# A change to a kernel

A Trainium2 kernel in raw Bass. Each change is traced through the code before it is run; then its result is given, and at the end why.

## The inputs

From the reference program:

~~~python
D_MODEL = 1024
BATCH = 1
SEQ = 1024
DEPTH = 1
GLA_HEADS = 4
GLA_DK = D_MODEL // 16
GLA_DV = D_MODEL // 8
GLA_RANK = 16
GLA_GATE_NORM = 16.0
ML_HEADS = 4
ML_DK = D_MODEL // 16
ML_DV = D_MODEL // 8
ML_CONV = 4
S5_GROUP = 16
S5_WIDTH = D_MODEL // 2
S5_GROUPS = S5_WIDTH // S5_GROUP
S5_STATE = 64
S5_DT_MIN = 0.001
S5_DT_MAX = 0.1
CHUNK = 64
FFN_HIDDEN = ((8 * D_MODEL + 767) // 768) * 256
N_BRANCH = 3
RMS_EPS = 1e-6
IN_SIZES = (
    GLA_HEADS * GLA_DK,
    GLA_HEADS * GLA_DK,
    GLA_HEADS * GLA_DV,
    GLA_RANK,
    GLA_HEADS * GLA_DV,
    ML_HEADS * ML_DK,
    ML_HEADS * ML_DK,
    ML_HEADS * ML_DV,
    ML_HEADS,
    ML_HEADS,
    ML_HEADS * ML_DV,
    S5_WIDTH,
    N_BRANCH * D_MODEL,
)
IN_DIM = sum(IN_SIZES)
DEPTH_2 = 2
MEM_LEN = 256
HEAD_DIM = 64
N_MIX_HEADS = D_MODEL // HEAD_DIM
N_MEM_HEADS = 4
N_TOK_HEADS = N_MIX_HEADS - N_MEM_HEADS
TOK_WIDTH = N_TOK_HEADS * HEAD_DIM
MEM_WIDTH = N_MEM_HEADS * HEAD_DIM
Q_LORA = 384
def setup_inputs(seed=0):
    out = dict(first_inputs(seed))
    for name, value in second_inputs(seed + 1).items():
        if name != "x":
            out[name + "_2"] = value
    return out
def setup_inputs(seed=0):
    import zlib
    import numpy as np
    out = dict(_drawn_inputs(seed))
    spreads = {}
    factors = {'ml_conv_b': 6.677,
     'ml_i_b': 7.322,
     's5_lam_re': 200.0,
     's5_glu_b': 8.0,
     'branch_gate_b': 8.0,
     'mla_q_norm_2': 8.0,
     'mla_kv_norm_2': 8.0,
     'lru_conv_b_2': 20.096,
     'lru_b_rgate_2': 64.0,
     'lru_b_igate_2': 56.961,
     'ln_g_2': 40.268,
     'ln_b_2': 21.52}
    for name, (base, spread) in spreads.items():
        noise = np.random.default_rng([zlib.crc32(name.encode()), seed]).standard_normal(out[name].shape)
        drawn = base * np.exp(spread * noise) if base else spread * noise
        out[name] = jnp.asarray(drawn.astype(out[name].dtype))
    for name, factor in factors.items():
        out[name] = (out[name] * factor).astype(out[name].dtype)
    return out
~~~

## The kernel

This version passes the check below. Parts that the changes do not touch are left out, as marked.

~~~python
import math
from contextlib import ExitStack
import numpy as np
import concourse.bass as bass
from concourse import mybir
F32 = mybir.dt.float32
F32R = mybir.dt.float32r
I32 = mybir.dt.int32
BF16 = mybir.dt.bfloat16
ACT = mybir.ActivationFunctionType
ALU = mybir.AluOpType
AX = mybir.AxisListType
P = 128
D = 1024
T = 1024
DT = D // P
HALF = 512
CH = T // P
RING = 4
RAW = 2
ADA_RING = 6
ADA_SLOTS = 48
ADA_EARLY = 16
SBUF_LO, SBUF_HI = 16512, 229344
SLOT = 8
# ... lines 26 to 32 left out
MEM = 256
# ... lines 34 to 41 left out
    at = 0
# ... lines 43 to 51 left out
NVEC = _columns()
CONST = {}
def _constants():
    at = 0
# ... lines 56 to 60 left out
NCONST = _constants()
class Count:
    def __init__(self, sem, n=0):
        self.sem, self.n = sem, n
# ... lines 65 to 82 left out
class Part:
    def __init__(self, sp=None, pe=None, act=None, dve=None, pool=None):
        self.sp, self.pe, self.act, self.dve, self.pool = sp, pe, act, dve, pool
        self.left = ()
# ... lines 87 to 92 left out
        at = next(first[2], None)
# ... lines 94 to 102 left out
def build(nc, a):
    ctx = ExitStack()
    with ctx:
        names = {}
        spans = []
        def sb_in(scope, name, shape, dt=F32, high=False):
            names[name] = names.get(name, 0) + 1
            name = f"{name}_sb{names[name]}"
            size = -(-int(np.prod(shape[1:])) * 4 // 32) * 32
            edges = sorted(spans)
            holes = list(zip([SBUF_LO] + [e for _, e in edges], [b for b, _ in edges] + [SBUF_HI]))
            fits = [(lo, hi) for lo, hi in holes if hi - lo >= size]
            assert fits, (name, size, holes)
            at = (fits[-1][1] - size) // 32 * 32 if high else fits[0][0]
            span = (at, at + size)
            spans.append(span)
            scope.callback(spans.remove, span)
            return nc.alloc_sbuf_tensor_at(name, shape, dt, offset=at)
        def sb_over(name, shape, dt, at):
            return nc.alloc_sbuf_tensor_at(name, shape, dt, offset=at)
# ... lines 123 to 128 left out
        def split_in(scope, name, n, cols=T, high=False):
# ... lines 130 to 135 left out
        def over(counts):
            for count, times in counts:
                spare.append(Count(count.sem, count.n + times))
        ps = ctx.enter_context(nc.psum_tensor("ps", [P, 8, HALF], F32))
        pair = [ps[:, 2 * p:2 * p + 2, :].rearrange("p a n -> p (a n)") for p in range(4)]
        raw_w = sb("raw_w", [P, RAW, SLOT * P])
        w_hi = sb("w_hi", [P, RING, SLOT, P], F32R)
        w_lo = sb("w_lo", [P, RING, SLOT, P], F32R)
        vec = sb("vec", [P, NVEC])
        cst = sb("cst", [P, NCONST])
# ... lines 146 to 155 left out
        w_full = [sem(f"w_full{s}") for s in range(RAW)]
        w_rounded = sem("w_rounded")
        w_split = sem("w_split")
# ... lines 159 to 161 left out
        ada_full = [sem(f"ada_full{s}") for s in range(ADA_RING)]
# ... lines 163 to 165 left out
        loaded = sem("loaded")
# ... lines 167 to 176 left out
        def feed_raw(sp, i, s0, per_body):
            for sl in range(per_body):
# ... lines 179 to 181 left out
                sp.wait_ge(w_split.sem, at_turn(i, per_body, n + 1))
                src = a["w"][n + RAW] if i is None else a["w"][i * per_body + n + RAW]
                sp.dma_start(raw_w[:, n % RAW], src).then_inc(w_full[n % RAW].sem, 16)
        def round_slot(act, i, n, per_body):
            if i is None and n >= n_slots:
                return
            act.wait_ge(w_full[n % RAW].sem, at_turn(i, 16 * per_body // RAW, 16 * (n // RAW + 1)))
            nc.scalar.activation(w_hi[:, n % RING].rearrange("p t m -> p (t m)"), raw_w[:, n % RAW], ACT.Copy
                                 ).then_inc(w_rounded.sem, 1)
        def rest_of_slot(pool, i, n, per_body):
# ... lines 192 to 195 left out
            nc.gpsimd.tensor_tensor(w_lo[:, n % RING].rearrange("p t m -> p (t m)"), raw_w[:, n % RAW], flat_hi,
                                    ALU.subtract).then_inc(w_split.sem, 1)
# ... lines 198 to 204 left out
        def linear(nm, kt, rhs, plan, emit, own=None, ntok=T, split_to=None, aside=None,
# ... lines 206 to 235 left out
            with nc.Block() as block:
# ... lines 237 to 245 left out
                def _(pe):
                    def body(i):
                        for u in range(U):
# ... lines 249 to 257 left out
                            for k in range(kt):
                                t = u * ktp + k
                                n = s0 + t // SLOT
                                if t % SLOT == 0:
                                    pe.wait_ge(w_split.sem, at_turn(i, slots, n + 1))
# ... lines 263 to 345 left out
        def token_major(chunks, cols, kt, lhs, dest, aside=None, aside_act=None):
# ... lines 347 to 350 left out
            with nc.Block() as block:
# ... lines 352 to 355 left out
                def _(pe):
                    for k in range(kt):
                        n = s0 + k // per
                        if k % per == 0:
                            pe.wait_ge(w_split.sem, n + 1)
# ... lines 361 to 394 left out
        def refill():
            slots = list(left)
            left.clear()
            def on_sp(sp):
                for n in slots:
                    yield 4.0
                    if n + RAW < n_slots:
                        sp.wait_ge(w_split.sem, n + 1)
                        sp.dma_start(raw_w[:, n % RAW], a["w"][n + RAW]).then_inc(w_full[n % RAW].sem, 16)
# ... lines 404 to 453 left out
        def prefetch(s0, slots, released):
            def program(sp):
                for sl in range(slots):
# ... lines 457 to 460 left out
                    sp.wait_ge(w_split.sem, n + 1)
                    sp.dma_start(raw_w[:, n % RAW], a["w"][n + RAW]).then_inc(w_full[n % RAW].sem, 16)
            return program
        bank_free = {}
        PAIRS = ((4, 5), (6, 7))
# ... lines 466 to 472 left out
        def dense(at, nm, kt, rhs, plan, emit, banks, pace=1.0, store=None, jobs=None, needs=None, due=None,
# ... lines 474 to 480 left out
            starts, now = [], at
            for u, hs, k in order:
                if due:
                    now = max(now, due[hs[-1]])
# ... lines 485 to 515 left out
            done = [max(freed[(u, h)] for h in range(2)) for u in range(nm)]
# ... lines 517 to 520 left out
            def on_pe(pe):
                there = set()
                for i, (u, hs, k) in enumerate(order):
# ... lines 524 to 528 left out
                    if first_use[slot_of(u, k)] == i:
                        pe.wait_ge(w_split.sem, n + 1)
# ... lines 531 to 568 left out
            def stores(sp):
                for u in range(nm):
                    yield time_of[job_at[last_job[u]]] + 1.5
                    sp.wait_ge(free[plan[u]].sem, done[u])
                    sp.dma_start(store[1](u), boxes[u][0]).then_inc(boxes[u][1], 16)
            def on_sp(sp):
                return ordered(fetch(sp), stores(sp)) if store else fetch(sp)
# ... lines 576 to 583 left out
        def dense_tokens(at, lhs, dest, banks, pace=1.0, store=None):
# ... lines 585 to 597 left out
            def on_pe(pe):
                for c, (b, before, *_) in enumerate(jobs):
                    for k in range(DT):
# ... lines 601 to 604 left out
                        if c == 0 and k % 2 == 0:
                            pe.wait_ge(w_split.sem, n + 1)
# ... lines 607 to 643 left out
            def on_sp(sp):
                return ordered(fetch(sp), stores(sp)) if store else fetch(sp)
# ... lines 646 to 651 left out
        def statistic(at, total, ready, banks, width, dg, st, root=True):
# ... lines 653 to 660 left out
            def on_pe(pe):
                yield at
                for wait in ready:
# ... lines 664 to 696 left out
            part.done = (half_spread.sem, tt)
            return part
        tokens = lambda h: slice(h * HALF, (h + 1) * HALF)
        LATE_HALVES = [(u, (0, 1)) for u in range(4)] + [(u, (h,)) for h in range(2) for u in range(4, 8)]
        EARLY_HALVES = [(u, (h,)) for h in range(2) for u in range(4)]
        def split_block(n, src, parts, mul=None, func=None):
# ... lines 703 to 732 left out
        def load(dst, src):
            with nc.Block() as block:
                @block.sync
                def _(sp):
                    sp.dma_start(dst, src).then_inc(loaded.sem, 16)
                    loaded.n += 16
                    sp.wait_ge(loaded.sem, loaded.n)
# ... lines 740 to 751 left out
        mem_k_out = nc.dram_tensor("mem_k_out", (2, 65, MEM_HEADS, MEM), F32, kind="Internal").ap()
        mem_v_out = nc.dram_tensor("mem_v_out", (2, P, MEM // P, MEM_HEADS, P), F32, kind="Internal").ap()
        kv_written = sem("mem_kv_written")
        wide_scope = ctx.enter_context(ExitStack())
        act0_wide = sb_in(wide_scope, "ada_silu", [P, DT, 32], high=True)
        own_row = sb_in(wide_scope, "ada_own_row", [P, 32], high=True)
        x0_scope = ctx.enter_context(ExitStack())
        x0 = sb_in(x0_scope, "x0", [P, DT, T], high=True)
        h_scope = ctx.enter_context(ExitStack())
        H = split_in(h_scope, "h", DT)
        h_lo_at = spans[-1][0]
        strip_of = lambda s: slice(32 * s, 32 * s + 32)
# ... lines 764 to 770 left out
        def pick_group(g, pick, bank, picked, link):
# ... lines 772 to 774 left out
            link(nc.vector.tensor_reduce(mod[:, 4 * g:4 * g + 4], pick, AX.X, ALU.add))
# ... lines 776 to 781 left out
        from_h = moving(H)
# ... lines 783 to 789 left out
        assert spans[-1][1] - q_at == 4 * ADA_RING * 2 * HALF
        with ExitStack() as scope:
            ada_w = sb_over("ada_w", [P, ADA_RING, 2, HALF], F32, q_at)
            pick = sb_in(scope, "ada_pick", [P, 4, 32])
            sq = sb_in(scope, "norm1_sq", [P, 2, HALF])
            total = sb_in(scope, "norm1_total", [P, T])
            dg = sb_in(scope, "norm1_diag", [P, 2, HALF // P, P])
            st = sb_in(scope, "norm1_stat", [P, 2, 2, HALF // P])
            silu_s, wide_s, picked, fold_s, ada_done = (sem("ada_silu"), sem("ada_wide"), sem("ada_picked"),
                                                        sem("ada_folded"), sem("ada_done"))
            x_s = [sem(f"x0_loaded{i}") for i in range(4)]
# ... lines 801 to 824 stand in the diff
                            pe.wait_ge(picked.sem, n // 4 - 1)
                        pe.wait_ge(ada_full[n % ADA_RING].sem, 16 * (n // ADA_RING + 1))
                        modulate(n, ada_w[:, n % ADA_RING], n // 4 % 2, ada_done)
                def on_act(act, link):
# ... lines 829 to 835 stand in the diff
                    yield 0.2
                    dve.wait_ge(silu_s.sem, 1)
                    link(nc.vector.tensor_reduce(own_row[:], ident.rearrange("p (s i) -> p i s", i=32), AX.X, ALU.add))
# ... lines 839 to 845 stand in the diff
                    folded([(0, ("pre1_w", 8))], link)
# ... lines 847 to 879 stand in the diff
                        if t >= 3:
                            act.wait_ge(acc_s.sem, n - 2)
                        elif h and t:
                            act.wait_ge(acc_s.sem, 7)
                        nc.scalar.activation(sq[:, t % 2] if t else total[:, tokens(h)], x0[:, t, tokens(h)], ACT.Square
                                             ).then_inc(sq_s.sem, 1)
# ... lines 886 to 898 stand in the diff
                    for t in range(10):
                        yield A + 1.2 * t
                        n = 8 * h + t
                        if t < 8:
                            if t == 0:
                                dve.wait_ge(*ready)
                                dve.wait_ge(fold_s.sem, 1)
                            nc.vector.scalar_tensor_tensor(x0[:, t, cols], x0[:, t, cols], fold[:, t:t + 1], ps[:, bank],
                                                           ALU.mult, ALU.mult).then_inc(scaled_s.sem, 1)
                        if t >= 2 and t % 2 == 0:
                            dve.wait_ge(hi_s.sem, n - 1)
                            if n == 2:
                                dve.wait_ge(kv_t.sem, 8)
                            nc.vector.scalar_tensor_tensor(H[1][:, t - 2, cols], x0[:, t - 2, cols], mod[:, t - 2:t - 1],
                                                           H[0][:, t - 2, cols].bitcast(F32), ALU.add, ALU.subtract
                                                           ).then_inc(lo_dve_s.sem, 1)
                def on_act(act, link):
                    for t in range(8):
                        yield A + 1.2 * t + 0.8
                        n = 8 * h + t
                        act.wait_ge(scaled_s.sem, n + 1)
                        if t % 2 == 0:
                            nc.scalar.activation(H[0][:, t, cols], x0[:, t, cols], ACT.Identity, bias=mod[:, t:t + 1]
                                                 ).then_inc(hi_s.sem, 1)
                        else:
                            nc.scalar.activation(x0[:, t, cols], x0[:, t, cols], ACT.Identity, bias=mod[:, t:t + 1]
                                                 ).then_inc(biased_s.sem, 1)
                            act.wait_ge(biased_s.sem, n // 2 + 1)
                            nc.scalar.activation(H[0][:, t, cols], x0[:, t, cols], ACT.Copy).then_inc(hi_s.sem, 1)
                def on_pool(pool, link):
                    for t in range(1, 8, 2):
                        yield A + 1.2 * t + 2.2
                        n = 8 * h + t
                        if n == 1:
                            pool.wait_ge(kv_t.sem, 8)
                        pool.wait_ge(hi_s.sem, n + 1)
                        nc.gpsimd.tensor_tensor(H[1][:, t, cols], x0[:, t, cols], H[0][:, t, cols].bitcast(F32),
                                                ALU.subtract).then_inc(lo_pool_s.sem, 1)
                return Part(None, None, on_act, on_dve, on_pool)
            memT = sb_over("mem_in", [P, DT, MEM], F32, h_lo_at)
            MT = (sb_over("mem_parts_hi", [P, DT, MEM], F32R, h_lo_at + 8 * T),
                  sb_over("mem_parts_lo", [P, DT, MEM], F32R, h_lo_at + 16 * T))
            km = [sb_in(scope, f"mem_k{layer}", [65, MEM_HEADS, MEM]) for layer in range(2)]
            vm = [sb_in(scope, f"mem_v{layer}", [P, MEM // P, MEM_HEADS, P]) for layer in range(2)]
            mem_s, mem_hi, mem_lo, one_s = sem("mem_loaded"), sem("mem_hi"), sem("mem_lo"), sem("mem_ones")
# ... lines 944 to 965 stand in the diff
                            for k in range(DT):
                                if n == 0:
                                    pe.wait_ge(mem_lo.sem, k + 1)
                                mm = three((w_hi[:, n % RING, k], w_lo[:, n % RING, k]), [tuple(x[:, k] for x in MT)],
                                           [ps[:, 4 + m, 0:MEM]], k == 0, k == DT - 1)
# ... lines 971 to 977 stand in the diff
                                wide = [w[:, n % RING].rearrange("p t m -> p (t m)")[:, lo:lo + MEM] for w in (w_hi, w_lo)]
                                for c in range(2):
                                    if layer and k == 0:
                                        pe.wait_ge(v_taken.sem, c + 1)
                                    mm = three(tuple(x[:, k, c * P:(c + 1) * P] for x in MT), [wide],
                                               [ps[:, 6 + c, 0:MEM]], k == 0, k == DT - 1)
# ... lines 984 to 1007 stand in the diff
                        nc.vector.memset(km[layer][64:65], 1.0)
                        link(nc.vector.memset(vm[layer][:], 1.0))
# ... lines 1010 to 1021 stand in the diff
                                src = ps[:, 6 + c, 0:MEM].rearrange("p (a b d) -> p a b d", b=2, d=64)[:, :, par]
                                ins = nc.vector.tensor_copy(vm[layer][:, c, par::2, 64 * par:64 * par + 64], src)
                            ins.then_inc(v_taken.sem, 1)
# ... lines 1025 to 1033 stand in the diff
            stream["slot"] += 8
            def there(k, h):
                waits = [((lo_pool_s if k % 2 else lo_dve_s).sem, 4 * h + k // 2 + 1)]
                return waits + ([(k_taken.sem, 4), (v_taken.sem, 4)] if k == 0 and h == 0 else [])
            def emit(e, link, m, cols, tile, src):
                if m < 2:
                    return nc.scalar.activation(q[:, m, cols], src, ACT.Copy, scale=DK ** -0.5)
# ... lines 1041 to 1049 stand in the diff
            over([(silu_s, 1), (wide_s, 1), (picked, ADA_EARLY // 4), (fold_s, 1), (sq_s, 16), (acc_s, 14), (scaled_s, 16),
                  (biased_s, 8), (hi_s, 16), (lo_dve_s, 8), (lo_pool_s, 8), (ada_done, ADA_EARLY),
                  *((x, 16) for x in x_s)])
        x0_scope.close()
        def late_modulation(scope, at, pace):
            slots = sb_in(scope, "ada_late", [P, 2, 2, HALF])
            pick = sb_in(scope, "ada_late_pick", [P, 4, 32])
            full = [sem_again(f"ada_late{j}") for j in range(2)]
            done, picked = sem_again("ada_late_done"), sem_again("ada_late_picked")
            n_late = ADA_SLOTS - ADA_EARLY
            L = lambda n: at + pace * n
            def on_sp(sp):
                for n in range(n_late):
                    yield L(n - 2) + 0.6
                    if n >= 2:
                        sp.wait_ge(*done.at(n - 1))
                    sp.dma_start(slots[:, n % 2].rearrange("p k m -> p (k m)"), a["ada"][ADA_EARLY + n]
                                 ).then_inc(full[n % 2].sem, 16)
            def on_pe(pe):
                for n in range(n_late):
# ... lines 1070 to 1073 left out
                    modulate(n, slots[:, n % 2], n // 4 % 2, done)
            def on_dve(dve, link):
                for g in range(n_late // 4):
                    yield L(4 * g + 3) + 1.2
                    dve.wait_ge(*done.at(4 * g + 4))
                    pick_group(g + ADA_EARLY // 4, pick[:], g % 2, (picked, picked.n + g + 1), link)
                link(nc.vector.tensor_tensor(mod[:, 16:48], mod[:, 16:48], V("ada_b", 16, 32), ALU.add))
                folded(enumerate([("post1_w", 16), ("pre2_w", 32), ("post2_w", 40)], 1), link)
            part = Part(on_sp, on_pe, None, on_dve)
            part.used = [*((f, 16 * n_late // 2) for f in full), (done, n_late), (picked, n_late // 4)]
# ... lines 1084 to 1117 left out
        gates_out = [nc.dram_tensor(f"gates_out{b}", (P, DT, T), F32, kind="Internal").ap() for b in range(3)]
# ... lines 1119 to 1122 left out
        def gate_to_memory(at, b, outbox, banks, pace, keep=0):
# ... lines 1124 to 1129 left out
        def merge_part(at, n, b, parts, scope, outbox, banks, pace=1.0, split_to=None, jobs=None, needs=None, keep=1):
# ... lines 1131 to 1183 left out
        with ExitStack() as s2:
# ... lines 1185 to 1190 left out
            def constants(sp):
                yield -20.0
                sp.dma_start(a2[:], a["gla_a2"]).then_inc(loaded.sem, 16)
                sp.dma_start(masks[:], a["masks"]).then_inc(loaded.sem, 16)
# ... lines 1195 to 1208 left out
            def scores():
                def on_pe(pe):
# ... lines 1211 to 1227 left out
                    pe.wait_ge(loaded.sem, loaded.n)
# ... lines 1229 to 1283 left out
                def on_dve(dve, link):
# ... lines 1285 to 1319 left out
                    for lev in range(8):
# ... lines 1321 to 1325 left out
                        for c4 in quads:
                            if lev:
                                yield begin_ + 1.6 + 2.0 * c4
                                if lev == 1 and c4 == 0:
                                    dve.wait_ge(loaded.sem, loaded.n)
# ... lines 1331 to 1531 left out
        with ExitStack() as s2:
# ... lines 1533 to 1567 left out
            def convolution():
# ... lines 1569 to 1588 left out
                def on_sp(sp):
                    for m, (out, box, *_) in enumerate(conv_places):
                        yield times[m] + 9.5
                        sp.wait_ge(silu_s.sem, m + 1)
                        sp.dma_start(ml_qk_out[:, m], out).then_inc(box, 16)
# ... lines 1594 to 1603 left out
            def ready(pe):
# ... lines 1605 to 1622 left out
        with ExitStack() as scope:
# ... lines 1624 to 1639 left out
            S = sb_in(scope, "s5_state", [P, 2, 4, P])
# ... lines 1641 to 1657 left out
            def states():
                def on_sp(sp):
                    yield -2.0
                    sp.dma_start(b_raw, a["s5_b"]).then_inc(in_s.sem, 16)
                    sp.dma_start(cT[:], a["s5_c"]).then_inc(in_s.sem, 16)
                    yield -1.0
                    for wait in u_written:
                        sp.wait_ge(*wait)
                    sp.dma_start(u_[:], s5_u_out).then_inc(u_s.sem, 16)
# ... lines 1667 to 1752 left out
                def on_pool(pool, link):
# ... lines 1754 to 1757 left out
                    nc.gpsimd.memset(S[:], 0.0).then_inc(zeroed.sem, 1)
# ... lines 1759 to 1776 left out
                def on_dve(dve, link):
# ... lines 1778 to 1862 left out
                    for q in range(4):
# ... lines 1864 to 1893 left out
                        tt(S[:, 1, :, 1:P], rot_[:, 1, :, 0:n], rot_[:, 3, :, 0:n], ALU.add).then_inc(state_ready.sem, 1)
# ... lines 1895 to 1917 left out
        with ExitStack() as scope:
# ... lines 1919 to 2017 left out
            def memory():
                def on_sp(sp):
                    yield -20.0
                    for dst, row in ((G, 0), (lf, 1)):
                        sp.dma_start(dst[:], rows_out[row]).then_inc(row_in.sem, 16)
                    for written in qk_written:
                        sp.wait_ge(*written)
                    sp.dma_start(qk[:], ml_qk_out).then_inc(qk_in.sem, 16)
                    yield 0.0
                    for written in values.written:
                        sp.wait_ge(*written)
                    for h in heads:
                        sp.dma_start(v[:, :, h, 0:P], ml_v_out[:, :, h * P:(h + 1) * P]).then_inc(v_in.sem, 16)
                    yield 14.0
                    sp.wait_ge(*gelu_s.at(4))
                    for written in og.written:
                        sp.wait_ge(*written)
                    sp.dma_start(og_[:], ml_og_out).then_inc(og_in.sem, 16)
# ... lines 2036 to 2306 left out
        H = MP
        from_h = moving(H)
# ... lines 2309 to 2312 left out
        with ExitStack() as scope:
            x1, x0 = (sb_in(scope, name, [P, DT, T]) for name in ("mixed", "x0_again"))
# ... lines 2315 to 2345 left out
            H_AT = [ends[0] + 30.5, ends[1] + 33.5]
            def residual(h, ready):
                A = ends[h] + 9.0
                cols = tokens(h)
                def on_sp(sp):
                    for t in range(8):
                        yield A + 1.7 * t + 3.0
                        sp.wait_ge(*res_s.at(8 * h + t + 1))
                        sp.dma_start(spilled[:, t, cols], x1[:, t, cols]).then_inc(stored.sem, 16)
                def on_dve(dve, link):
                    for t in range(10):
                        yield A + 1.7 * t
                        if t < 8:
                            if t == 0:
                                dve.wait_ge(*ready)
# ... lines 2361 to 2393 left out
            def normed(h, ready):
                A = H_AT[h]
                cols = tokens(h)
                def on_dve(dve, link):
                    for t in range(10):
                        yield A + 1.1 * t
                        if t < 8:
                            n = 8 * h + t
                            if t == 0:
                                dve.wait_ge(*ready)
# ... lines 2404 to 2450 left out
            hidden = dense(H_AT[0] + 5.5, 4, 8, from_h, ["act", "dve"] * 2, emit, PAIRS, jobs=EARLY_HALVES, needs=there,
                           due=[A + 5.5 for A in H_AT], keep=1)
            def begin_x0(sp):
                yield mixed.job_end[(0, (0, 1))] + 2.0
                sp.wait_ge(act_free.sem, mixed.freed[0])
                sp.dma_start(x0[:], a["x"]).then_inc(x0_s.sem, 16)
# ... lines 2457 to 2463 left out
        with ExitStack() as scope:
            turned = [split_in(scope, f"ffn_t{i}", 4, HALF) for i in range(1, 5)]
            S = sb_in(scope, "ffn_weight_sums", [P, 4, 4 * P])
# ... lines 2467 to 2552 left out
            def products():
                into = (0, 1, 3, 0, 3, 0, 2)
                begins = (True, True, True, False, False, False, True)
                MOVING = (("h", 0, 0), ("h", 1, 0), ("t", 0), ("t", 1), ("h", 1, 1), ("t", 2), ("t", 3))
                def moving_of(j, k):
                    what = MOVING[j]
# ... lines 2559 to 2582 left out
                def round_weight(act, g, j):
# ... lines 2584 to 2589 left out
                    if kind == "raw":
                        slot = n0 + 2 * g + m
                        act.wait_ge(w_full[slot % RAW].sem, 16 * (slot // RAW + 1))
# ... lines 2593 to 2630 left out
                def on_pool(pool, link):
# ... lines 2632 to 2638 left out
                    nc.gpsimd.tensor_copy(act0[:, 3:4], act0[:, 3:4]).then_inc(w_split.sem, 2 * WINO)
# ... lines 2640 to 2642 left out
                def on_dve(dve, link):
                    tt = nc.vector.tensor_tensor
                    def sums():
                        for g in range(WINO):
                            yield 10.5 if g == 0 else G(g - 1) + 7.4
                            for m in range(2):
                                slot = n0 + 2 * g + m
                                dve.wait_ge(w_full[slot % RAW].sem, 16 * (slot // RAW + 1))
                            if g:
                                dve.wait_ge(*split_s.at(7 * g))
                            tt(S[:, 0], raw_of(g, 1, 0), raw_of(g, 1, 1), ALU.add).then_inc(sums_s.sem, 1)
                            dve.wait_ge(*sums_s.at(4 * g + 1))
                            tt(S[:, 1], S[:, 0], raw_of(g, 0, 0), ALU.subtract).then_inc(sums_s.sem, 1)
                            dve.wait_ge(*sums_s.at(4 * g + 2))
                            tt(S[:, 3], raw_of(g, 0, 1), S[:, 1], ALU.subtract).then_inc(sums_s.sem, 1)
                            tt(S[:, 2], raw_of(g, 0, 0), raw_of(g, 1, 0), ALU.subtract).then_inc(sums_s.sem, 1)
# ... lines 2659 to 2688 left out
                def on_sp(sp):
                    for g in range(WINO):
                        yield F1 if g == 0 else G(g) + 2.0
                        sp.wait_ge(*split_s.at(7 * g + 7))
                        for n in (n0 + 2 * g + 2, n0 + 2 * g + 3):
                            sp.dma_start(raw_w[:, n % RAW], a["w"][n]).then_inc(w_full[n % RAW].sem, 16)
                    for i in range(3):
                        n = n0 + 2 * WINO + i
                        yield G(WINO - 1, 2 * i + 2) + 5.0
                        sp.wait_ge(w_split.sem, n + 1)
                        sp.dma_start(raw_w[:, n % RAW], a["w"][n + RAW]).then_inc(w_full[n % RAW].sem, 16)
# ... lines 2700 to 2714 left out
        H = tuple(sb_over(f"h2_{part}", [P, DT, T], F32R, hid_at + n * DT * T * 4) for n, part in enumerate(("hi", "lo")))
        from_h = moving(H)
        c = sb_over("latents", [P, 5, T], F32, hid_at + 2 * DT * T * 4)
        with ExitStack() as scope:
# ... lines 2719 to 2744 left out
            def passes():
                def on_pe(pe):
                    for j, (p, k) in enumerate(steps):
                        yield j * STEP
                        n = s0 + j // 2
                        if k % 2 == 0:
                            pe.wait_ge(w_split.sem, n + 1)
# ... lines 2752 to 2830 left out
            def residual(h, A, ready, bank):
                cols = tokens(h)
                def on_sp(sp):
                    def fetch():
                        for t in range(8):
                            n = 8 * h + t
                            yield A + 1.7 * (t - 4) + 2.6
                            if n >= 4:
                                sp.wait_ge(*res_s.at(n - 3))
                            sp.dma_start(x1r[:, n % 4], spilled[:, t, cols]).then_inc(x1_s[n % 4].sem, 16)
                    def keep():
                        for t in range(8):
                            yield A + 1.7 * t + 3.0
                            sp.wait_ge(*res_s.at(8 * h + t + 1))
                            sp.dma_start(spilled[:, t, cols], X2[:, t, cols]).then_inc(stored.sem, 16)
                    return ordered(fetch(), keep())
                def on_dve(dve, link):
                    for t in range(10):
                        n = 8 * h + t
                        yield A + 1.7 * t
                        if t < 8:
                            if t == 0:
                                dve.wait_ge(*ready)
# ... lines 2854 to 2890 left out
            H_AT = [e + 13.0 for e in ends]
# ... lines 2892 to 2899 left out
            latents = dense(ends[1], 4, 8, from_h, ["act"] * 4, emit, PAIRS, jobs=EARLY_HALVES, needs=there,
                            due=[ends[1], H_AT[1] + 13.0], keep=1)
# ... lines 2902 to 2922 left out
        def attention(iters, U, dq, keys_n, scale, q_of, k_of, v_of, out_of, sfx, rounded, project=None, gating=None,
# ... lines 2924 to 2974 left out
            with ExitStack() as scope:
# ... lines 2976 to 2992 left out
                with nc.Block() as block:
# ... lines 2994 to 3000 left out
                    if causal:
                        @block.sync
                        def _(sp):
                            def feed(u):
                                n = s0 + u + RING
                                sp.wait_ge(w_split.sem, n + 1)
                                sp.dma_start(raw_w[:, n % RAW], a["w"][n + RAW]).then_inc(w_full[n % RAW].sem, 16)
# ... lines 3008 to 3024 left out
                        def _(pool):
                            opening.emptied(pool)
                            def key_low(u):
                                pool.wait_ge(act_free.sem, b_e["act"] + after["act"][at[("K", u, 0)]])
# ... lines 3029 to 3300 left out
        def memory_branch(layer, qm, Z, pairs=None, behind=(), pairs_scope=None):
# ... lines 3302 to 3338 left out
        def closing_norm(layer, z_parts, x, x_loaded, needs, kept, split, scope):
# ... lines 3340 to 3481 left out
            def normed(h, A, ready, bank):
                cols = tokens(h)
                def on_sp(sp):
                    for t in range(8):
                        yield A + 1.3 * t + 3.0
                        sp.wait_ge(*biased_s.at(8 * h + t + 1))
                        sp.dma_start(kept[:, t, cols], x[:, t, cols]).then_inc(stored.sem, 16)
# ... lines 3489 to 3560 left out
        with ExitStack() as scope:
# ... lines 3562 to 3595 left out
            with ExitStack() as s2:
# ... lines 3597 to 3687 left out
                def memory_heads(A, S, pace, ready):
                    X = lambda n: S + pace * n
                    def on_sp(sp):
                        yield A - 3.0
                        for wait in ready:
                            sp.wait_ge(*wait)
                        sp.wait_ge(kv_written.sem, kv_written.n)
                        sp.dma_start(km[:], mem_k_out[0]).then_inc(km_s.sem, 16)
                        sp.dma_start(vm[:], mem_v_out[0]).then_inc(vm_s.sem, 16)
                        yield A + 16.5
                        sp.wait_ge(*neg_s.at(1))
                        sp.dma_start(mem_rows_out, neg[:]).then_inc(row_s.sem, 16)
                        sp.wait_ge(*row_s.at(16))
                        sp.dma_start(qm[64:65].rearrange("p u n -> p (u n)"),
                                     mem_rows_out.rearrange("(o c) j -> o (c j)", o=1)).then_inc(row_in.sem, 16)
                        for u in range(MEM_HEADS):
                            yield X(4 * u + 6) + 6.0
                            sp.wait_ge(*made_s.at(2 * u + 2))
                            sp.dma_start(mem_z_out[64 * (u % 2):64 * (u % 2) + 64, u // 2], qm[0:64, u]
                                         ).then_inc(mem_z_s.sem, 16)
# ... lines 3708 to 3800 left out
            H = sb_over("z0_hi", [P, DT, T], F32R, g_at), sb_over("z0_lo", [P, DT, T], F32R, z_at)
# ... lines 3802 to 3811 left out
            class Opening:
                done = constants_s
# ... lines 3814 to 3900 left out
        from_h = moving(H)
        with ExitStack() as scope:
# ... lines 3903 to 3911 left out
            early = dense(ready_at[0] + 6.0, 4, 8, from_h, ["act"] * 4, emit, PAIRS, jobs=EARLY_HALVES, needs=there,
                          due=[at + 6.0 for at in ready_at], keep=1)
# ... lines 3914 to 3920 left out
        with ExitStack() as scope:
# ... lines 3922 to 3954 left out
            def recurrence():
                G = [at + 2.0 for at in conv_at]
                def on_sp(sp):
                    yield -1.0
                    for j in range(2):
                        sp.dma_start(gw[:, SLOT * j:SLOT * (j + 1)].rearrange("p t m -> p (t m)"), a["lru_gates"][j]
                                     ).then_inc(gw_s.sem, 16)
# ... lines 3962 to 4118 left out
    at, parts = 0, []
# ... lines 4120 to 4125 left out
    for layer in range(2):
# ... lines 4127 to 4167 left out
        at, n = VEC[name]
# ... lines 4169 to 4189 left out
        at, n = CONST[name]
# ... lines 4191 to 4246 left out
~~~

## The check

Each version is built for the chip and then run in the instruction-level simulator with its race detector on. The run must end, and the outputs must be finite and agree with the reference within bounds. A version can fail by a data race, a semaphore race, a deadlock, NaN or inf, wrong values, a read of memory that it has not written, or a refusal by the build. The simulator fills memory that was never written with NaN and refuses most reads of bytes that still belong to an earlier tile.

## Change 1, to the kernel above

~~~diff
--- before.py
+++ after.py
@@ -801,24 +801,54 @@
             sq_s, acc_s, scaled_s, biased_s, hi_s, lo_dve_s, lo_pool_s = (
                 sem("norm1_squares"), sem("norm1_sums"), sem("norm1_scaled"), sem("norm1_biased"), sem("norm1_hi"),
                 sem("norm1_lo_dve"), sem("norm1_lo_pool"))
-            S = lambda n: 12.0 + 2.2 * n
-            X = lambda i: 4.0 + 8.0 * i
-            K = lambda n: 15.0 + 3.2 * n
-            N0 = S(ADA_EARLY) + 2.0
+            MB_US = 0.39
+            fetched = [("vec", 0), ("cst", 0), ("w", 0), ("w", 1), ("mem", 0), ("ada", 0), ("ada", 1), ("x", 0), ("ada", 2),
+                       ("ada", 3), ("ada", 4), ("ada", 5), ("w", 2), ("x", 1), ("ada", 6), ("ada", 7), ("w", 3), ("ada", 8),
+                       ("ada", 9), ("x", 2), ("ada", 10), ("ada", 11), ("w", 4), ("ada", 12), ("ada", 13), ("w", 5),
+                       ("ada", 14), ("ada", 15), ("x", 3), ("w", 6), ("w", 7)]
+            megabytes = {"vec": 0.15, "cst": 0.6, "w": 0.524, "mem": 1.05, "ada": 0.524, "x": 1.05}
+            lands, now = {}, 0.0
+            for what, n in fetched:
+                now += megabytes[what] / MB_US
+                lands[(what, n)] = now
+            S, at = [], 0.0
+            for n in range(ADA_EARLY):
+                at = max(lands[("ada", n)] + 0.5, at + 1.3)
+                S.append(at)
+            X = lambda i: lands[("x", i)]
+            K, at = [], 13.0
+            for n in range(8):
+                at = max(lands[("w", n)] + 4.0, at)
+                K.append(at)
+                at += 3.2
+            K.append(at)
+            FOLDED = S[-1] + 4.0
+            H0 = K[-1] + 0.1
             def modulation():
                 def on_sp(sp):
-                    yield -10.0
-                    sp.dma_start(vec[:], a["vec"]).then_inc(loaded.sem, 16)
-                    sp.dma_start(cst[:], a["cst"]).then_inc(loaded.sem, 16)
-                    for n in range(ADA_EARLY):
-                        yield S(n - ADA_RING) + 1.0
-                        if n >= ADA_RING:
-                            sp.wait_ge(ada_done.sem, n - ADA_RING + 1)
-                        sp.dma_start(ada_w[:, n % ADA_RING].rearrange("p k m -> p (k m)"), a["ada"][n]
-                                     ).then_inc(ada_full[n % ADA_RING].sem, 16)
+                    for what, n in fetched:
+                        yield lands[(what, n)] - 12.0
+                        if what == "vec":
+                            sp.dma_start(vec[:], a["vec"]).then_inc(loaded.sem, 16)
+                        if what == "cst":
+                            sp.dma_start(cst[:], a["cst"]).then_inc(loaded.sem, 16)
+                        if what == "mem":
+                            sp.dma_start(memT[:], a["mem"]).then_inc(mem_s.sem, 16)
+                        if what == "w":
+                            if n >= RAW:
+                                sp.wait_ge(w_split.sem, n - RAW + 1)
+                            sp.dma_start(raw_w[:, n % RAW], a["w"][n]).then_inc(w_full[n % RAW].sem, 16)
+                        if what == "ada":
+                            if n >= ADA_RING:
+                                sp.wait_ge(ada_done.sem, n - ADA_RING + 1)
+                            sp.dma_start(ada_w[:, n % ADA_RING].rearrange("p k m -> p (k m)"), a["ada"][n]
+                                         ).then_inc(ada_full[n % ADA_RING].sem, 16)
+                        if what == "x":
+                            where = slice(4 * (n % 2), 4 * (n % 2) + 4), tokens(n // 2)
+                            sp.dma_start(x0[:, where[0], where[1]], a["x"][:, where[0], where[1]]).then_inc(x_s[n].sem, 16)
                 def on_pe(pe):
                     for n in range(ADA_EARLY):
-                        yield S(n)
+                        yield S[n]
                         if n == 0:
                             pe.wait_ge(wide_s.sem, 1)
                         if n % 4 == 0 and n >= 8:
@@ -829,7 +859,7 @@
                     yield 0.0
                     act.wait_ge(loaded.sem, 32)
                     nc.scalar.activation(act0[:], V("c", 0, 8), ACT.Silu).then_inc(silu_s.sem, 1)
-                    yield N0
+                    yield FOLDED
                     act.wait_ge(silu_s.sem, 1)
                     nc.scalar.activation(act0[:, 1:2], act0[:, 1:2], ACT.Copy).then_inc(act_free.sem, 8)
                 def on_dve(dve, link):
@@ -839,7 +869,7 @@
                     nc.vector.tensor_copy(act0_wide[:], act0[:].unsqueeze(2).broadcast_to([P, DT, 32])
                                           ).then_inc(wide_s.sem, 1)
                     for g in range(ADA_EARLY // 4):
-                        yield S(4 * g + 4) + 0.6
+                        yield S[4 * g + 3] + 1.4
                         dve.wait_ge(ada_done.sem, 4 * g + 4)
                         pick_group(g, pick[:], g % 2, (picked, g + 1), link)
                     link(nc.vector.tensor_tensor(mod[:, 0:16], mod[:, 0:16], V("ada_b", 0, 16), ALU.add))
@@ -847,33 +877,32 @@
                     nc.vector.memset(act0[:, 0:1], 0.0).then_inc(dve_free.sem, 8)
                     nc.vector.tensor_copy(act0[:, 2:3], act0[:, 2:3]).then_inc(fold_s.sem, 1)
                 return Part(on_sp, on_pe, on_act, on_dve)
-            split_at = lambda n: 10.5 + 2.6 * n if n < RING else K(n - RING) + 4.6
+            split_at = []
+            for n in range(RING + 8):
+                ready = (lands[("w", n)] if n < 8 else split_at[n - RAW] + 4.5) + 1.5
+                split_at.append(max(ready, K[n - RING + 1] + 1.6) if n >= RING else ready)
             def first_slots():
                 def on_sp(sp):
-                    for n in range(RING + 8 + RAW):
-                        yield -3.0 + 0.1 * n if n < RAW else split_at(n - RAW) + 2.6
-                        if n >= RAW:
-                            sp.wait_ge(w_split.sem, n - RAW + 1)
+                    for n in range(8, RING + 8 + RAW):
+                        yield split_at[n - RAW] + 2.6
+                        sp.wait_ge(w_split.sem, n - RAW + 1)
                         sp.dma_start(raw_w[:, n % RAW], a["w"][n]).then_inc(w_full[n % RAW].sem, 16)
                 def on_act(act, link):
-                    for n in range(RING):
-                        yield split_at(n) - 1.4
+                    for n in range(RING + 8):
+                        yield split_at[n] - 1.4
+                        if n >= RING:
+                            act.wait_ge(kv_t.sem, n - RING + 1)
                         round_slot(act, None, n, 0)
                 def on_pool(pool, link):
                     for n in range(RING + 8):
-                        yield split_at(n)
+                        yield split_at[n]
                         rest_of_slot(pool, None, n, 0)
                 return Part(on_sp, None, on_act, None, on_pool)
             def squares():
                 quarters = [(2 * h + k, h, t) for h in range(2) for k in range(2) for t in range(4 * k, 4 * k + 4)]
-                def on_sp(sp):
-                    for i in range(4):
-                        yield X(i)
-                        where = slice(4 * (i % 2), 4 * (i % 2) + 4), tokens(i // 2)
-                        sp.dma_start(x0[:, where[0], where[1]], a["x"][:, where[0], where[1]]).then_inc(x_s[i].sem, 16)
                 def on_act(act, link):
                     for i, h, t in quarters:
-                        yield X(i) + 7.0 + 0.8 * (t % 4)
+                        yield X(i) + 0.6 + 1.0 * (t % 4)
                         if t % 4 == 0:
                             act.wait_ge(x_s[i].sem, 16)
                         n = 7 * h + t
@@ -886,13 +915,13 @@
                 def on_dve(dve, link):
                     for i, h, t in quarters:
                         if t:
-                            yield X(i) + 8.0 + 0.8 * (t % 4)
+                            yield X(i) + 1.6 + 1.0 * (t % 4)
                             dve.wait_ge(sq_s.sem, 8 * h + t + 1)
                             if t > 1:
                                 dve.wait_ge(acc_s.sem, 7 * h + t - 1)
                             nc.vector.tensor_tensor(total[:, tokens(h)], total[:, tokens(h)], sq[:, t % 2], ALU.add
                                                     ).then_inc(acc_s.sem, 1)
-                return Part(on_sp, None, on_act, on_dve)
+                return Part(None, None, on_act, on_dve)
             def normed(h, A, ready, bank):
                 cols = tokens(h)
                 def on_dve(dve, link):
@@ -944,22 +973,20 @@
             kv_t, k_taken, v_taken = sem("mem_kv"), sem("mem_k_taken"), sem("mem_v_taken")
             def memory_keys():
                 def on_sp(sp):
-                    yield -2.5
-                    sp.dma_start(memT[:], a["mem"]).then_inc(mem_s.sem, 16)
                     for layer in range(2):
-                        yield K(4 * layer + 4) + 3.0
+                        yield K[4 * layer + 4] + (12.0 if layer == 0 else 8.0)
                         sp.wait_ge(one_s.sem, layer + 1)
                         sp.wait_ge(k_taken.sem, 2 * layer + 2)
                         sp.wait_ge(v_taken.sem, 2 * layer + 2)
                         sp.dma_start(mem_k_out[layer], km[layer][:]).then_inc(kv_written.sem, 16)
                         sp.dma_start(mem_v_out[layer], vm[layer][:]).then_inc(kv_written.sem, 16)
-                    yield N0 + 20.0
+                    yield H0 + 20.0
                     sp.wait_ge(kv_written.sem, 64)
                 def on_pe(pe):
                     for layer in range(2):
                         for m in range(2):
                             n = 4 * layer + m
-                            yield K(n)
+                            yield K[n]
                             pe.wait_ge(w_split.sem, n + 1)
                             if layer:
                                 pe.wait_ge(k_taken.sem, m + 1)
@@ -971,7 +998,7 @@
                             mm.then_inc(kv_t.sem, 1)
                         for part in range(2):
                             n = 4 * layer + 2 + part
-                            yield K(n)
+                            yield K[n]
                             pe.wait_ge(w_split.sem, n + 1)
                             for k in range(4 * part, 4 * part + 4):
                                 lo = k % 4 * MEM
@@ -984,24 +1011,18 @@
                             mm.then_inc(kv_t.sem, 1)
                 def on_act(act, link):
                     for t in range(DT):
-                        yield 9.0 + 0.4 * t
+                        yield lands[("mem", 0)] + 0.6 + 0.5 * t
                         if t == 0:
                             act.wait_ge(mem_s.sem, 16)
                         nc.scalar.activation(MT[0][:, t], memT[:, t], ACT.Copy).then_inc(mem_hi.sem, 1)
                     for layer in range(2):
                         for m in range(2):
                             n = 4 * layer + m
-                            yield K(n + 1) + 0.2
+                            yield K[n] + 3.4
                             act.wait_ge(kv_t.sem, n + 1)
                             nc.scalar.activation(km[layer][0:64, 2 * m], ps[0:64, 4 + m, 0:MEM], ACT.Copy)
                             nc.scalar.activation(km[layer][0:64, 2 * m + 1], ps[64:128, 4 + m, 0:MEM], ACT.Copy
                                                  ).then_inc(k_taken.sem, 1)
-                            round_slot(act, None, n + RING, 0)
-                        for part in range(2):
-                            n = 4 * layer + 2 + part
-                            yield K(n + 1) + 0.3
-                            act.wait_ge(kv_t.sem, n + 1)
-                            round_slot(act, None, n + RING, 0)
                 def on_dve(dve, link):
                     for layer in range(2):
                         yield 1.0 + layer
@@ -1010,12 +1031,12 @@
                         nc.vector.tensor_copy(act0[:, 4 + layer:5 + layer], act0[:, 4 + layer:5 + layer]
                                               ).then_inc(one_s.sem, 1)
                     for t in range(DT):
-                        yield 9.6 + 0.4 * t
+                        yield lands[("mem", 0)] + 1.2 + 0.5 * t
                         dve.wait_ge(mem_hi.sem, t + 1)
                         nc.vector.tensor_tensor(MT[1][:, t], memT[:, t], MT[0][:, t].bitcast(F32), ALU.subtract
                                                 ).then_inc(mem_lo.sem, 1)
                     for layer in range(2):
-                        yield K(4 * layer + 4) + 0.2
+                        yield K[4 * layer + 3] + 3.4
                         dve.wait_ge(kv_t.sem, 4 * layer + 4)
                         for c in range(2):
                             for par in range(2):
@@ -1025,9 +1046,9 @@
                 return Part(on_sp, on_pe, on_act, on_dve)
             parts = [memory_keys()]
             for h in range(2):
-                at = X(2 * h + 1) + 12.0
+                at = X(2 * h + 1) + 6.0
                 root = statistic(at, total[:, tokens(h)], [(acc_s.sem, 7 * h + 7)], (2 + h,), D, dg[:, h], st[:, h])
-                parts += [root, normed(h, max(at + 8.0, N0 + 10.0 * h), root.done, 2 + h)]
+                parts += [root, normed(h, max(at + 8.0, FOLDED + 10.0 * h), root.done, 2 + h)]
             act_free.n += 8
             dve_free.n += 8
             loaded.n += 32
@@ -1041,9 +1062,9 @@
                 if m < 4:
                     return nc.vector.tensor_copy(k_[:, m - 2, cols], src)
                 return nc.scalar.activation(small[:, cols], src[0:68], ACT.Copy)
-            heads_in = dense(N0 + 6.0, 5, 8, from_h, ["act", "act", "dve", "dve", "act"], emit, PAIRS,
+            heads_in = dense(H0, 5, 8, from_h, ["act", "act", "dve", "dve", "act"], emit, PAIRS,
                              jobs=[(u, (h,)) for h in range(2) for u in range(4)] + [(4, (0, 1))], needs=there,
-                             due={0: N0 + 6.0, 1: N0 + 16.0})
+                             due={0: H0, 1: max(H0, FOLDED + 16.0)})
             side_by_side(modulation(), first_slots(), squares(), *parts, heads_in)
             kv_written.n += 64
             over([(mem_s, 16), (mem_hi, 8), (mem_lo, 8), (one_s, 2), (kv_t, 8), (k_taken, 4), (v_taken, 4)])
~~~

### Trace

1. The hunks, in order.
 - Constants: `S`, `X`, `K` and `N0` give way to tables computed from `fetched`, `megabytes` and `MB_US`, plus `FOLDED` and `H0`.
 - `modulation` on SP: all first loads (`vec`, `cst`, `raw_w` slots 0 to 7, `memT`, `ada_w`, `x0`) go into one ordered program with waits on `w_split` and `ada_done`.
 - `modulation` on PE, ACT and DVE: only times move (`S[n]`, `FOLDED`, `S[4 * g + 3] + 1.4`).
 - `first_slots`: SP keeps slots 8 to 13. ACT now rounds slots 0 to 11, with a `kv_t` wait from slot 4 on.
 - `squares`: its SP program goes; the ACT and DVE times change.
 - `memory_keys`: its `memT` load and its `round_slot` calls go; the times change.
 - The two `statistic` and `normed` calls and the `dense` call get new start times.

2. Landing times are running sums of megabytes over 0.39. Through x1 the sum is 8.616, so X(1) = 22.092. Through w3 it is 26.123 µs, and ada 15 lands at 42.251. Through x3 the sum is 0.75 + 22·0.524 + 1.05 + 4.2 = 17.528, so X(3) = 44.944. Then w6 lands at 46.287 and w7 at 47.631.

3. `S`: S[0] = 9.146, S[3] = 15.869, S[14] = 41.408 and S[15] = max(42.751, 42.708) = 42.751. `FOLDED` = 46.751. `K`: 13, 16.2, 23.400, 30.123, 39.533, 43.564, 50.287, then K[7] = max(51.631, 53.487) = 53.487 and K[8] = 56.687. `H0` = 56.787.

4. Do the SP waits close? w2 waits for `w_split` 1, which needs w0. ada 6 waits for `ada_done` 1, whose ada 0 is issued earlier. w6 waits for `w_split` 5, so slot 4 must be rounded. That rounding waits for `kv_t` 1, which comes from product 0 on slot 0 and `memT`, both issued earlier. w7 waits for `w_split` 6 and so for `kv_t` 2, likewise. First trip, middle trip and last are satisfied by earlier loads.

5. Can rounding slot n overwrite a weight still being read? `act.wait_ge(kv_t.sem, n - RING + 1)` makes slot 4 wait for product 0, slot 7 for product 3 and slot 11 for product 7. The ring entry has been read by then. `split_at` is 4.767, 6.110, 20.900, 27.623, 37.033, 41.064, 47.787, 49.131, 53.787, 55.131, 59.787, 61.131. The index `K[n - RING + 1]` reaches 8 and `K` has nine entries. The overwrite suspicion on `w_hi` closes at the added wait.

6. Does ACT's new order hold? Round 4 stands at 35.633, the key copy for `kv_t` 5 at 42.933, round 6 at 46.387, the copy for `kv_t` 6 at 46.964 and round 7 at 47.731. Product 4 needs slot 4 and product 5 needs slot 5, both rounded before those copies. The ACT list closes.

7. The modulation banks: PE at n = 8 (27.967) waits for `picked` 1, made by the DVE pick at 17.269. At n = 12 it waits for `picked` 2, from the pick at 26.679. Both picks precede those waits in time and depend on no later PE work.

8. Now the DVE list around `FOLDED`. `normed(0)` starts at A = max(22.092 + 6 + 8, 46.751) = 46.751. Its trip t = 2 stands at 46.751 + 2.4 = 49.151 and holds `if n == 2:` `dve.wait_ge(kv_t.sem, 8)`. That wait protects `H[1]`, whose bytes `memT` and the two `MT` parts occupy.

9. The DVE program of `squares` for the last quarter stands at `X(i) + 1.6 + 1.0 * (t % 4)` with X(3) = 44.944: 46.544, 47.544, 48.544 and, for t = 7, 49.544. The t = 7 addition is the one that raises `acc_s` to 14. Its time, 49.544, is later than 49.151, so it is issued on DVE after the `kv_t` 8 wait. Is that harmful? Only if `kv_t` 8 depends on `acc_s` 14.

10. `kv_t` 8 comes from product n = 7 on PE, at K[7] = 53.487. The second `statistic` starts at X(3) + 6 = 50.944, and its PE program opens `yield at` then `for wait in ready:`, with `ready` = `(acc_s.sem, 7 * 1 + 7)`, that is 14. On PE the order is product 6 at 50.287, then the wait for `acc_s` 14 at 50.944, then product 7 at 53.487. A wait in an engine's stream stops what stands behind it; the Trainium skill's architecture page says each engine has its own instruction stream and program counter.

11. So DVE stands at `kv_t` ≥ 8 with the fourteenth `acc_s` increment behind it, and PE stands at `acc_s` ≥ 14 with the eighth `kv_t` increment behind it. Can either be met otherwise? `acc_s` is raised only in the `squares` DVE program, seven times per half: 14 in all, 13 before the block. `kv_t` is raised only by the four products of each layer: eight in all, seven before the block. Neither count has a spare increment.

12. Does the merge order really follow these times? The bodies of `side_by_side` and of the merge that it uses are left out except `at = next(first[2], None)`. That line advances one program to its next time, and every part yields absolute times, as a merge by time requires. The gaps are 0.39 µs on DVE and 2.5 µs on PE, with no ties. Before the change, the squares ended at X(3) + 8.0 + 2.4 = 38.4, and `normed` could not start before N0 = 49.2, so the same pair of waits was in the harmless order.

13. Remaining places. Pool's `kv_t` 8 wait stands at 46.751 + 1.2 + 2.2 = 50.151, after slot 7's split at 49.131, so it does not hold back product 7. The v copy for layer 1 on DVE (56.887) comes after the block. The new loads write the same buffers with the same increments, and no operand changes kind. No space is added.

14. Weighed: the memory orderings traced close, and the certain fault is the cycle between DVE at 49.151 and PE at 50.944. It depends on issue order alone, so it occurs on every schedule, before any output is written. The forecast is a hang.

Verdict before the run: it deadlocks (chance of passing: 4 in 100).

### Result

The version deadlocked.

~~~text
DeadlockException: Deadlock detected!
simulate(): machine quiescent with 44 timeline(s) still parked — deadlock:
  core 0 I-1084: parked on SemWait { wait: SyncWait { sync_type: semaphore, id: 151, ant_name: Some("mem_kv"), wait_mode: sem_ge_imm, wait_value: Some(8), wait_reg: None }, receive_overhead_ns: 7 }
  core 0 I-1155: parked on SemWait { wait: SyncWait { sync_type: semaphore, id: 151, ant_name: Some("mem_kv"), wait_mode: sem_ge_imm, wait_value: Some(8), wait_reg: None }, receive_overhead_ns: 8 }
  core 0 I-139: parked on SemWait { wait: SyncWait { sync_type: semaphore, id: 103, ant_name: Some("w_split"), wait_mode: sem_ge_imm, wait_value: Some(9), wait_reg: None }, receive_overhead_ns: 0 }
  core 0 I-506: parked on SemWait { wait: SyncWait { sync_type: semaphore, id: 141, ant_name: Some("norm1_sums"), wait_mode: sem_ge_imm, wait_value: Some(14), wait_reg: None }, receive_overhead_ns: 29 }
[cut]
~~~

## Trying a fix

Steps 8 to 11 found it: `mem_kv` 8 parks DVE and Pool, `norm1_sums` 14 parks PE before product 7; the message is cut. Moving only the addition may leave later statistic work behind DVE's wait, so this patch moves the second statistic, which then must follow product 7 and the last v copy.

~~~diff
--- before.py
+++ after.py
@@ -1047,5 +1047,5 @@
             parts = [memory_keys()]
             for h in range(2):
-                at = X(2 * h + 1) + 6.0
+                at = max(X(2 * h + 1) + 6.0, H0 + 0.2 if h else 0.0)
                 root = statistic(at, total[:, tokens(h)], [(acc_s.sem, 7 * h + 7)], (2 + h,), D, dg[:, h], st[:, h])
                 parts += [root, normed(h, max(at + 8.0, FOLDED + 10.0 * h), root.done, 2 + h)]
~~~

The second statistic moves from 50.944 to 56.987, behind product 7 at 53.487 and the v copy at 56.887, so `kv_t` 8 no longer needs `acc_s` 14. The first stays at 28.092. `normed(1)` moves to 64.987; its last low part stands near 75.6, likely before the second half's products, whose times are left out. The statistic now interleaves with `dense` in another bank. No count or space changes; a hidden second fault remains the main risk. Chance of passing: 82 in 100.

The patched version passed the check.

The run confirms that starting the second `statistic` behind product 7 removes the deadlock; the patched version was not run on a chip. The patch cures the cycle. Its 56.987 also waits out the v copy at 56.887, a margin that no run tested alone and that rests on left-out lines of `statistic`. The "must" above is therefore too strong for the v copy: the printed lines show no cycle that needs it, since that copy waits only for `kv_t` 8. It gives up the overlap of that statistic with product 7. DVE's wait at 49.151 still holds back the addition at 49.544 and could be moved too.

## Why change 1 failed

Where two engines run merged programs, a wait must not stand ahead of an increment on which the other engine's matching increment depends. The rule comes from the code: neither semaphore has another increment. Before the change the sums ended ahead of N0 = 49.2, the earliest start of `normed`. A chip would hang too; the debugging page of the Trainium skill names unsatisfiable waits as a cause. Not run on one.

The trace in hindsight. The forecast was right. Steps 8 to 11 decided it, and they hold.

Step 12 rested on the left-out bodies of `side_by_side` and of the merge that it uses, taking the merge to follow the yielded times; the deadlock and the pass of the patched version, which changes start times alone, agree with that order. Step 10 used the left-out rest of `statistic` only up to its first waits.

Step 13's claim that Pool "does not hold back product 7" stands: slot 7 is split at 49.131, before 50.151. The parked `w_split` 9 is likely SP's slot 10 load, waiting for the split of slot 8 at 53.787, behind Pool's wait: a consequence of the cycle. No second fault showed.

To carry over. When scheduled times move several programs merged onto shared engines, recompute the issue order of each wait against the increments behind it on the same engine, and follow every pair of engines for a cycle, here `kv_t` 8 against `acc_s` 14.
